# A change to a kernel

A Trainium2 kernel in raw Bass. Each change is traced through the code before it is run; then its result is given, and at the end why.

## The inputs

From the reference program:

~~~python
D_MODEL = 2048
BATCH = 1
SEQ = 256
DEPTH = 1
DEC_BATCH = 8
DEC_SEQ = 4
PAST_LEN = 2048
PAGE_SIZE = 128
RW_HEAD = 64
RW_WIDTH = D_MODEL // 2
RW_HEADS = RW_WIDTH // RW_HEAD
RW_DECAY_RANK = 64
RW_ICLR_RANK = 64
RW_COLS = 3 * RW_WIDTH + RW_DECAY_RANK + RW_ICLR_RANK
RW_SPLITS = (RW_WIDTH, 2 * RW_WIDTH, 3 * RW_WIDTH, 3 * RW_WIDTH + RW_DECAY_RANK)
GN_EPS = 64e-5
ML_HEADS = 4
ML_V_WIDTH = D_MODEL // 2
ML_QK_WIDTH = ML_V_WIDTH // 2
ML_DV = ML_V_WIDTH // ML_HEADS
ML_DQK = ML_QK_WIDTH // ML_HEADS
ML_CHUNK = 64
ML_COLS = 2 * ML_QK_WIDTH + 2 * ML_V_WIDTH + 2 * ML_HEADS
ML_SPLITS = (ML_QK_WIDTH, 2 * ML_QK_WIDTH, 2 * ML_QK_WIDTH + ML_V_WIDTH,
             2 * ML_QK_WIDTH + 2 * ML_V_WIDTH, 2 * ML_QK_WIDTH + 2 * ML_V_WIDTH + ML_HEADS)
POOL_WIDTH = D_MODEL // 2
POOL_WINDOWS = (2, 4, 8, 16)
POOL_GROUPS = len(POOL_WINDOWS)
POOL_GW = POOL_WIDTH // POOL_GROUPS
POOL_BUF = max(POOL_WINDOWS) - 1
N_BRANCH = 3
GATE_COLS = N_BRANCH * D_MODEL
~~~

The reference program's inputs, by name, type and shape:

~~~text
x_prompt: float32 [1, 256, 2048]
x_sample: float32 [8, 4, 2048]
cache_mem_k: float32 [1, 8, 256, 4, 128]
cache_mem_v: float32 [1, 8, 256, 4, 128]
state_rwkv_s: float32 [1, 8, 16, 64, 64]
state_rwkv_shift: float32 [1, 8, 3200]
state_mlstm_c: float32 [1, 8, 4, 128, 256]
state_mlstm_n: float32 [1, 8, 4, 128]
state_mlstm_m: float32 [1, 8, 4]
state_pool: float32 [1, 8, 15, 1024]
mem_prompt: float32 [1, 256, 2048]
g_mix: float32 [1, 2048]
w_in: float32 [1, 2048, 13448]
rw_mu: float32 [1, 3200]
rw_w0: float32 [1, 1024]
rw_w2: float32 [1, 64, 1024]
rw_a0: float32 [1, 1024]
rw_a2: float32 [1, 64, 1024]
rw_k_k: float32 [1, 1024]
rw_k_a: float32 [1, 1024]
rw_r_k: float32 [1, 1024]
rw_gn_w: float32 [1, 1024]
rw_gn_b: float32 [1, 1024]
ml_b_i: float32 [1, 4]
ml_b_f: float32 [1, 4]
ml_gn_w: float32 [1, 1024]
pool_w: float32 [1, 4, 256, 256]
pool_scale: float32 [1, 1024]
w_up_rwkv: float32 [1, 1024, 2048]
w_up_mlstm: float32 [1, 1024, 2048]
w_up_pool: float32 [1, 1024, 2048]
w_out: float32 [1, 2048, 2048]
g_xa: float32 [1, 2048]
g_mem: float32 [1, 2048]
xa_wq: float32 [1, 2048, 512]
xa_wk: float32 [1, 2048, 512]
xa_wv: float32 [1, 2048, 512]
xa_wo: float32 [1, 512, 2048]
g_moe: float32 [1, 2048]
moe_wr1: float32 [1, 2048, 4]
moe_br1: float32 [1, 4]
moe_wr2: float32 [1, 2048, 32]
moe_br2: float32 [1, 32]
moe_wg: float32 [1, 32, 2048, 256]
moe_wu: float32 [1, 32, 2048, 256]
moe_wd: float32 [1, 32, 256, 2048]
g_final: float32 [2048]
~~~

## The kernel

This version passes the check below. Parts that the changes do not touch are left out, as marked.

~~~python
from contextlib import ExitStack
import numpy as np
import concourse.bass as bass
from concourse import mybir
F32 = mybir.dt.float32
F32R = mybir.dt.float32r
ALU = mybir.AluOpType
ACT = mybir.ActivationFunctionType
AX = mybir.AxisListType
P = 128
D = 2048
KD = D // P
NPR = 256
NB, NL = 8, 4
NSM = NB * NL
T = NPR + NSM
HALF = D // 2
KH = HALF // P
RWT = 25
XW = 1 + NPR + NB * (1 + NL)
MLH, DQK, DV = 4, 128, 256
# ... lines 22 to 26 left out
XH = 4
WORK = 11680
FRONT = 11504
GATE_SLOT, UP_SLOT, OUT_SLOT = (1, 0), (2, 3), (1, 2, 0)
NE = 32
SLOT = 4096
# ... lines 33 to 35 left out
BLK = 32
# ... lines 37 to 50 left out
    ss, ts = s % NSM, t[:, :NSM]
# ... lines 52 to 65 left out
    at, o = {}, 0
    for n, a in c.items():
        at[n] = (o, o + a.shape[1])
        o += a.shape[1]
    return np.concatenate([a.astype(np.float32) for a in c.values()], 1), at
CONST, CONST_AT = constants()
# ... lines 72 to 78 left out
class Steps:
    def __init__(self, ctx, nc, name, steps):
        self.sem = ctx.enter_context(nc.semaphore(name))
        self.steps = list(steps)
        assert len(set(self.steps)) == len(self.steps)
        self.place = {s: n + 1 for n, s in enumerate(self.steps)}
        self.n = len(self.steps)
        self.next = 0
        self.lap = 0
    def at(self, step, i=0):
        return (i + self.lap) * self.n + self.place[step]
    def done(self, ins, step):
        assert self.steps[self.next % self.n] == step, (step, self.steps[self.next % self.n])
        self.next += 1
        ins.then_inc(self.sem, 1)
    def left_out(self, eng, step, i, count=1):
        assert self.steps[self.next % self.n] == step
        eng.wait_ge(self.sem, self.at(step, i) - 1)
        self.next += count
        eng.sem_inc(self.sem, count)
NPAST = RWT * NB + KH * NB * BUF
def program(nc, A, O):
    with ExitStack() as ctx:
        at = {}
        def sb(name, shape, c=ctx):
            at[name] = -(-nc.sbuf_base // 32) * 32
            return c.enter_context(nc.sbuf_tensor(name, shape, F32))
        def rounded(name, shape, over, words=0):
            return nc.alloc_sbuf_tensor_at(name, shape, F32R, offset=at[over] + 4 * words)
        def placed(name, shape, over, words=0):
            return nc.alloc_sbuf_tensor_at(name, shape, F32, offset=at[over] + 4 * words)
        def sem(name, c=ctx):
            return c.enter_context(nc.semaphore(name))
        const = sb("const", [P, CONST.shape[1]])
        param = sb("param", [P, NPARAM])
        ring = sb("ring", [P, 4, SLOT])
        xn = sb("xn", [P, KD, T])
        mrg = sb("mrg", [P, KD, T])
        ps = ctx.enter_context(nc.psum_tensor("ps", [P, 8, 512], F32))
        def K(name, rows=P, a=0, b=None, base=0):
            lo, hi = CONST_AT[name]
            return const[base:base + rows, lo + a:(hi if b is None else lo + b)]
        def par(name, i=0):
            if isinstance(i, int):
                return param[:, PARAM_AT[name] + i:PARAM_AT[name] + i + 1]
            return param[:, bass.ds(i + PARAM_AT[name], 1)]
        gate_slots, up_slots = [sem(f"gate_slot{s}") for s in range(2)], [sem(f"up_slot{s}") for s in range(2)]
# ... lines 126 to 131 left out
        with ExitStack() as mix:
            rwx = sb("rwx", [P, RWT, XW], mix)
            o_ml = sb("o_ml", [P, KH, T], mix)
            o_pool = sb("o_pool", [P, KH, T], mix)
# ... lines 136 to 145 stand in the diff
            early_in = sem("early_in")
            late = expert_places(locals())
# ... lines 148 to 150 left out
POOL_TILES, LORA, GIF, Q0, K0, V0, O0, RW0, TILES = 8, 8, 9, 10, 14, 18, 26, 34, 58
PLACES = (2, 2, 1, 1, 2)
def stage_front(nc, ctx0, A, O, env):
    ring, xn, mrg, ps, const, param, K, par, rwx, o_ml, o_pool, rounded, placed = (
        env[k] for k in "ring xn mrg ps const param K par rwx o_ml o_pool rounded placed".split())
    with ExitStack() as ctx:
# ... lines 157 to 163 stand in the diff
        poolx = placed("poolx", [P, KH, PW], "ring", 10240)
# ... lines 165 to 180 left out
        sq = placed("sq", [P, 2, T], "front", 7680 + T * 3)
# ... lines 182 to 187 left out
        gif = placed("gif", [8, T], "front", 10672)
        pout = placed("pout", [P, KH, 9, BUF], "o_ml")
# ... lines 190 to 195 stand in the diff
        x_in = [sem(f"f_x{n}") for n in range(4)]
        slot = [sem(f"f_slot{s}") for s in range(SLOTS)]
        first_w, first_high = [sem(f"f_first{n}") for n in range(3)] + [slot[0]], sem("f_firsth")
        squares, rooted, summed, variance, inverse = (sem(f"f_{n}") for n in "squares rooted summed var inverse".split())
        x_high, x_rest, w_high, w_low, high_used, tile_done, evac, carried = (
            sem(f"f_{n}") for n in "xh xl wh wl used tile evac carried".split())
# ... lines 202 to 207 stand in the diff
        pe_steps, dve_steps, act_steps, pool_steps = ["fg", "gt"] + heads("pool") + turned, [], [], []
        dve_steps = ["fx", "ig", "mn", "lf", "bcum", "g", "gmax", "M", "m", "wd", "wl"]
        act_steps = ["abs", "exp", "ln", "emt", "wprev", "ws", "gt"] + heads("pool") + turned
# ... lines 211 to 221 left out
        g_ = Steps(ctx, nc, "f_pool", pool_steps + ["pout", "ktm0", "ktm1", "gain", "y0", "o0", "ktm2", "y1", "o1", "ktm3", "y2", "o2", "y3"])
# ... lines 223 to 458 left out
        def _(act):
            fn = nc.scalar.activation
            def split(t):
                if t >= TILES:
                    return
                act.wait_ge(slot[t % SLOTS], 16 * (t // SLOTS + 1))
                if t >= 2:
                    act.wait_ge(w_low, t - 1)
                    act.wait_ge(high_used, t - 1)
                fn(high[:, t % 2, :, :], raw[:, t % SLOTS, :, :], ACT.Copy).then_inc(w_high, 1)
# ... lines 469 to 488 left out
            def square_of(h):
# ... lines 490 to 492 left out
                a.done(fn(sq[:, :, :], o_ml[:, 2 * h:2 * h + 2, :], ACT.Square), f"sq{h}")
# ... lines 494 to 499 stand in the diff
            act.wait_ge(loaded, 16)
            for n in range(4):
                act.wait_ge(x_in[n], 16)
                for k in range(4 * n, 4 * n + 4):
                    fn(x_h[:, k, :], x[:, k, :], ACT.Copy, scale=par("g_mix", k)).then_inc(x_high, 1)
                act.wait_ge(first_w[n], 16)
                fn(high[:, 0, 4 * n:4 * n + 4, :], raw[:, 0, 4 * n:4 * n + 4, :], ACT.Copy).then_inc(w_high if n == 3 else first_high, 1)
            for t in range(O0):
# ... lines 508 to 522 left out
                if GIF + 11 <= t < GIF + 15:
# ... lines 524 to 530 stand in the diff
            values(1)
            for h in H:
# ... lines 533 to 541 left out
                a.done(fn(cq[:, :], ps[0:NSM, 0, 0:DV], ACT.Copy), f"c{h}")
# ... lines 543 to 548 stand in the diff
                if h:
# ... lines 550 to 558 left out
                if h == MLH - 1:
                    square_of(h)
# ... lines 561 to 566 stand in the diff
        def _(dve):
            ts, tt, stt = nc.vector.tensor_scalar, nc.vector.tensor_tensor, nc.vector.scalar_tensor_tensor
            def rest(t):
                dve.wait_ge(w_high, t + 1)
                tt(w_rest[:, t % SLOTS, :, :], raw[:, t % SLOTS, :, :], high[:, t % 2, :, :], ALU.subtract).then_inc(w_low, 1)
            def evacuate(t):
                dve.wait_ge(tile_done, t + 1)
                if t == O0:
                    dve.wait_ge(q.sem, q.at("vt21"))
                scale = DQK ** -0.5 if K0 <= t < V0 else 1.0
                for o, lo, hi, by_seq in outputs(t):
                    n = 8 if t == GIF else P
                    src, by = ps[0:n, bank(t), lo:hi], rstd[0:n, lo:hi]
                    if by_seq:
                        src, by = bl(src), bl(by)
                    ins = stt(out=o, in0=src, scalar=scale, in1=by, op0=ALU.mult, op1=ALU.mult)
                ins.then_inc(evac, 1)
            def step(t):
                rest(t)
                evacuate(t - 1)
# ... lines 587 to 699 left out
            for h in H:
# ... lines 701 to 716 left out
                if h:
# ... lines 718 to 729 stand in the diff
# ... lines 730 to 741 left out
            for h in H:
                src = poolx[:, 2 * h:2 * h + 2, :]
# ... lines 744 to 773 left out
# ... lines 774 to 779 stand in the diff
                    pool.wait_ge(q.sem, q.at(f"dB{h - 1}"))
                g_.done(tt(ktm[:, :, :], kt[0:NSM, 2, :].unsqueeze(1).to_broadcast([NSM, NB, P]),
                           K("of_seq", NSM).unsqueeze(2).to_broadcast([NSM, NB, P]), ALU.mult), f"ktm{h}")
            def gated(h):
                pool.wait_ge(a.sem, a.at(f"sq{h}"))
                o = o_ml[:, 2 * h:2 * h + 2, :]
                g_.done(tt(o, o, mlu[:, 8 + 2 * h:10 + 2 * h, :], ALU.mult), f"y{h}")
            def finished(h):
# ... lines 788 to 793 stand in the diff
            for k in range(KH):
                ins = ts(mlu[:, 8 + k, :], mlu[:, 8 + k, :], par("ml_gn", k), None, ALU.mult)
            g_.done(ins, "gain")
            pool.wait_ge(g_.sem, g_.at("gain"))
            for h in H[:-1]:
                gated(h)
# ... lines 800 to 806 stand in the diff
    with ExitStack() as ctx:
# ... lines 808 to 813 stand in the diff
        dx = sb("dx", [P, XW])
# ... lines 815 to 821 stand in the diff
# ... lines 822 to 829 left out
        cen, ec, st0, st1 = sb("cen", [P, 2]), sb("ec", [P, 2]), sb("st0", [P, P]), sb("st1", [P, 64])
# ... lines 831 to 834 left out
        whole = ring[:, :, :].rearrange("p s n -> p (s n)")
        raw, w_up = (whole[:, lo:hi].rearrange("p (u k n) -> p u k n", u=2, n=P) for lo, hi in ((0, 4096), (6144, 8192)))
        w_rest, high = rounded("r_rest", [P, 2, KD, P], "ring"), rounded("r_high", [P, KD, P], "ring", 4096)
        x_h, x_old, x_new = env["x_h"], env["x_l"], env["x_new"]
        x_l, x_le = rounded("rx_low", [P, KD - 1, T], "ring", 8192), rounded("rx_low_end", [P, T], "x_low_end")
        low = lambda k: x_l[:, k, :] if k < KD - 1 else x_le[:, :]
        scratch = whole[:, 8192 + (KD - 1) * T:4 * SLOT]
        kkm = scratch[:, 0:1024].rearrange("p (h c x t) -> p h c x t", h=2, c=2, x=2)
        bbm = scratch[:, 1024:2048].rearrange("p (h c x t) -> p h c x t", h=2, c=2, x=2)
        um = scratch[:, 2048:2560].rearrange("p (j t) -> p j t", j=4)
# ... lines 845 to 850 stand in the diff
        seq = lambda x: x[:, NPR:T].rearrange("p (b l) -> p b l", l=NL)
        mixed = sem("w_mixed")
# ... lines 853 to 876 stand in the diff
        carrier = sem("w_carrier")
        block = ctx.enter_context(nc.Block())
        N = KH
# ... lines 880 to 884 left out
        def _(sp):
            def load_gate(name, i):
                n = ("00", "01", "10", "11").index(name)
                settled(sp)
                src = A["w_g1"][bass.ds(i, 1), n, :, :].rearrange("o p n -> (o p) n")
                sp.dma_start(raw[:, n % 2, :, :].rearrange("p k n -> p (k n)"), src).then_inc(gate_slots[n % 2], 16)
# ... lines 891 to 903 left out
            def store(i):
                sp.wait_ge(v.sem, v.at("s1", i))
                settled(sp)
                sp.dma_start(tile(O["rw_p"], i), st1[:, :]).then_inc(stp_out, 16)
                sp.wait_ge(v.sem, v.at("dsp", i))
                settled(sp)
                sp.dma_start(O["rw_s"][bass.ds(i, 1), :, :, :].rearrange("o p b v -> (o p) b v"), sts[:, :, :]).then_inc(st_out, 16)
# ... lines 911 to 914 left out
            with sp.Fori(0, N - 1) as i:
# ... lines 916 to 920 left out
                sp.wait_ge(q.sem, q.at("G11", i))
                load_gate("01", i + 1)
                stored(i)
                load_small(i + 1)
            load_own(N - 1)
            sp.wait_ge(q.sem, q.at("H11", N - 1))
            sp.dma_start(ring[:, GATE_SLOT[0], :], A["w_gate"][0, :, :]).then_inc(env["merge_slots"][GATE_SLOT[0]], 16)
            store(N - 1)
            sp.wait_ge(q.sem, q.at("G11", N - 1))
# ... lines 930 to 935 left out
        def _(pe):
            mm, ident = nc.tensor.matmul, K("ident")
            pe.sem_inc(q.sem, q.n)
            with pe.Fori(0, N) as i:
# ... lines 940 to 952 stand in the diff
                    if lo == 0:
                        pe.wait_ge(a.sem, a.at("h" + name[1:], i))
                        if name == "G00":
                            pe.wait_ge(xl_in, KD)
                            pe.wait_ge(v.sem, v.at("s11", i - 1))
                        elif name == "G01":
                            pe.wait_ge(a.sem, a.at("ys", i - 1))
                        else:
# ... lines 961 to 966 stand in the diff
                                q.done(ins, "H" + name[1:])
                            continue
                        if k == 0:
                            pe.wait_ge(v.sem, v.at("l" + name[1:], i))
                        ins = mm(o, w_rest[:, b, k, :], x_h[:, k, :], start=False, stop=(k == KD - 1))
# ... lines 972 to 979 stand in the diff
                q.done(mm(ps[:, 2, 0:T], wa[0:64, :], lora[0:64, :], start=True, stop=True), "z")
                q.done(mm(ps[:, 3, 0:T], wa[64:128, :], lora[64:128, :], start=True, stop=True), "a")
# ... lines 982 to 988 stand in the diff
# ... lines 989 to 997 left out
                for x in H:
                    for h in H:
                        b = 3 + 2 * x + h
                        if b == 5:
                            pe.wait_ge(a.sem, a.at("tr1", i))
# ... lines 1003 to 1010 left out
                        pe.wait_ge(a.sem, a.at("tr2", i))
# ... lines 1012 to 1019 left out
                    pe.wait_ge(g_.sem, g_.at("x1" if l == 1 else "x2", i))
# ... lines 1021 to 1053 left out
                filler("G10", 0, 17)
                forward(1)
# ... lines 1056 to 1083 stand in the diff
                    for g in range(2):
# ... lines 1085 to 1091 stand in the diff
                for j in range(4):
                    mm(ps[block_(1), 4, j * BLK:(j + 1) * BLK], uc[block_(1), j, :], zc[block_(1), j, :], start=True, stop=True)
                    for g in range(2):
# ... lines 1095 to 1114 stand in the diff
                    ins = mm(ps[:, 4, 64 * h:64 * h + 64], kkm[:, h, 0, 0, :], vt(0, h), start=True, stop=True)
# ... lines 1116 to 1122 left out
                pe.wait_ge(a.sem, a.at("gs", i))
                pe.wait_ge(v.sem, v.at("u6", i))
# ... lines 1125 to 1135 left out
                pe.wait_ge(a.sem, a.at("sas", i))
# ... lines 1137 to 1152 left out
                pe.wait_ge(v.sem, v.at("s0", i))
                q.done(mm(ps[:, 4, 0:P], kr[:, 0, P:NPR], st0[:, :], start=False, stop=True), "g1")
                filler("G11", 17, 24)
                pe.wait_ge(a.sem, a.at("g1", i))
# ... lines 1157 to 1163 left out
                pe.wait_ge(a.sem, a.at("sa1", i))
# ... lines 1165 to 1173 left out
                pe.wait_ge(g_.sem, g_.at("nx", i))
# ... lines 1175 to 1178 left out
                pe.wait_ge(v.sem, v.at("ysum", i))
# ... lines 1180 to 1182 left out
                pe.wait_ge(v.sem, v.at("s1", i))
                pe.wait_ge(a.sem, a.at("sq", i))
                q.done(mm(ps[:, 2, 0:T], K("heads"), csm, start=True, stop=True), "var")
        @block.scalar
        def _(act):
# ... lines 1188 to 1190 left out
            fn(lora[0:64, :], lora[0:64, :], ACT.Tanh).then_inc(mixed, 1)
# ... lines 1192 to 1198 stand in the diff
                        act.wait_ge(gate_slots[n % 2], i * 32 + 16 * (n // 2) + 16)
                        act.wait_ge(q.sem, q.at("H" + order[n - 1], i if n else i - 1))
# ... lines 1201 to 1210 stand in the diff
                a.done(fn(ekap, kk, ACT.Square), "kksq")
# ... lines 1212 to 1220 left out
                act.wait_ge(a.sem, a.at("ek", i))
# ... lines 1222 to 1226 left out
                for c in range(3):
# ... lines 1228 to 1231 left out
                    else:
# ... lines 1233 to 1238 stand in the diff
                        act.wait_ge(q.sem, q.at(f"t{l - 1}", i))
                    a.done(fn(zc, ps[:, 3:7, 0:BLK], ACT.Copy), f"z{l}")
                    if l == 3:
                        act.wait_ge(q.sem, q.at("sz1", i))
                        a.done(fn(sz, ps[upper, 7, 0:64].rearrange("p (h t) -> p h t", h=2), ACT.Copy), "sz1")
# ... lines 1244 to 1250 stand in the diff
                act.wait_ge(q.sem, q.at("z5", i))
                fn(zc[block_(1), :, :], ps[block_(1), 3, 0:P].rearrange("p (j t) -> p j t", j=4), ACT.Copy)
                a.done(fn(zc[block_(3), :, :], ps[block_(3), 5, 0:P].rearrange("p (j t) -> p j t", j=4), ACT.Copy), "z5")
                act.wait_ge(v.sem, v.at("ua", i))
# ... lines 1255 to 1257 left out
                act.wait_ge(q.sem, q.at("z6", i))
                a.done(fn(z6, ps[64:128, 3, 0:256].rearrange("p (j t) -> p j t", j=4), ACT.Copy), "z6")
                tanh("10")
                act.wait_ge(q.sem, q.at("gs", i))
                a.done(fn(rhs[:, 0, :], ps[:, 4, 0:P], ACT.Copy), "g0")
                act.wait_ge(q.sem, q.at("gs", i))
                a.done(fn(rhs[upper, 2, :], ps[upper, 4, P:2 * P], ACT.Copy), "gs")
                act.wait_ge(q.sem, q.at("sas", i))
# ... lines 1266 to 1282 stand in the diff
        @block.vector
        def _(dve):
# ... lines 1285 to 1301 left out
            mix_samples(rwx[:, 24, :], lora, par("mu", 24)).then_inc(mixed, 1)
            dve.wait_ge(mixed, 2)
            for n, (out, row) in enumerate(((k, 8), (r, 0))):
                tt(dx[:, 0:XW - 1], rwx[:, row, 0:XW - 1], rwx[:, row, 1:XW], ALU.subtract).then_inc(dxd, 1)
                dve.wait_ge(dxd, 2 + 2 * n)
                mix(rwx[:, row, :], out, par("mu", row)).then_inc(dxd, 1)
                dve.wait_ge(dxd, 3 + 2 * n)
            ts(kk, k, par("k_k", 0), None, ALU.mult).then_inc(dxd, 1)
            dve.wait_ge(dxd, 6)
            with dve.Fori(0, N) as i:
                W = lambda s: dve.wait_ge(v.sem, v.at(s, i))
                WQ = lambda s: dve.wait_ge(q.sem, q.at(s, i))
                WA = lambda s: dve.wait_ge(a.sem, a.at(s, i))
                i2 = i * 2
# ... lines 1316 to 1321 stand in the diff
                        v.done(ins, "l" + name)
# ... lines 1323 to 1359 left out
                        dve.wait_ge(g_.sem, g_.at("m0", i) if d else g_.at("m1", i - 1))
# ... lines 1361 to 1432 left out
                dve.wait_ge(g_.sem, g_.at("sx0", i))
# ... lines 1434 to 1457 left out
                rest("11", 0, 8)
# ... lines 1459 to 1470 stand in the diff
                v.done(ins, "s1a")
# ... lines 1472 to 1495 left out
        def _(pool):
# ... lines 1497 to 1503 left out
            nc.gpsimd.memset(tm64[:, :, :], 0.0).then_inc(cleared, 1)
# ... lines 1505 to 1512 stand in the diff
                    g_.done(tt(sxm[:, l, :, :], sk[upper, :, 0, :],
                               K(f"seq_level{LEVELS[l]}", NSM, base=NSM).unsqueeze(1).to_broadcast([NSM, 2, NSM]), ALU.mult), f"sx{l}")
                pool.wait_ge(v.sem, v.at("sk1", i))
                pool.wait_ge(g_.sem, g_.at("x1", i))
                sample_level(0)
                pool.wait_ge(g_.sem, g_.at("sx0", i))
                g_.done(tt(xm[:, 2:NIN, :, :], bc[:, :, :].unsqueeze(1).to_broadcast([P, NIN - 2, 4, BLK]),
                           level(2, NIN - 2).unsqueeze(2).to_broadcast([P, NIN - 2, 4, BLK]), ALU.mult), "x2")
# ... lines 1521 to 1534 stand in the diff
def of_own_seq(x):
    return x.rearrange("p (b n) -> p b n", n=NSM + NL)[:, :, 0:NL]
def cross_places(env):
    placed, rounded = env["placed"], env["rounded"]
# ... lines 1539 to 1545 left out
def expert_places(env):
    placed, rounded = env["placed"], env["rounded"]
# ... lines 1548 to 1554 left out
def load_half(sp, A, env, n, j, u, to=None, done=None):
    src = A["w_egu"][bass.ds(j, 1), n, :, :] if n < 4 else A["w_ed"][bass.ds(j, 1), n - 4, :, :]
    src = src.rearrange("o p n -> (o p) n")
# ... lines 1558 to 1560 left out
    ring, xn, mrg, ps, const, K, par, rwx, rounded, placed = (
        env[k] for k in "ring xn mrg ps const K par rwx rounded placed".split())
# ... lines 1563 to 1568 left out
        sem = lambda n: ctx.enter_context(nc.semaphore(n))
        gate, up = placed("gate", [P, 2, T], "work", 4096), placed("up", [P, 2, T], "work", 4672)
        x_h, x_l, rstd = env["x_h"], env["x_new"], env["rstd"]
# ... lines 1572 to 1575 left out
        rest = places["rest"]
# ... lines 1577 to 1583 left out
        N, TILES = KH // 2, KD + 3 * XH
# ... lines 1585 to 1678 left out
            def turn(i, first, last):
                for d in range(4):
                    pe.wait_ge(wh, i * 4 + d + 1)
                    pe.wait_ge(v.sem, v.at(f"s{d - 2}", i) if d >= 2 else v.at(f"s{d + 2}", i - 1))
                    q.done(product(d % 2, KD, wide_h[:, d % 2], gate_cols(rest, d), x_h, x_l, w_used,
                                   (wl, i * 4 + d + 1)), f"G{d}")
                    pe.wait_ge(uh, i * 4 + d + 1)
                    pe.wait_ge(v.sem, v.at(f"u{d - 2}", i) if d >= 2 else v.at(f"u{d + 2}", i - 1))
                    q.done(product(2 + d % 2, KH, half_h[:, d % 2], up_cols(rest, d), r_h, r_l, u_used, (ul, i * 4 + d + 1),
                                   (rh, rl) if first and d == 0 else None), f"U{d}")
# ... lines 1689 to 1736 left out
            def turn(i, first, last):
                for d in range(4):
                    if not (last and d == 3):
                        split_gate(d + 1, i)
                        split_up(d + 1, i)
                    else:
                        split_out(0)
                    act.wait_ge(v.sem, v.at(f"s{d}", i))
                    a.done(nc.scalar.activation(gate[:, d % 2, :], gate[:, d % 2, :], ACT.Sigmoid), f"G{d}")
# ... lines 1746 to 1797 left out
            def turn(i, first, last):
                for d in range(4):
                    if not (last and d == 3):
                        rest_gate(d + 1, i)
                        rest_up(d + 1, i)
                    else:
                        rest_out(0)
                    dve.wait_ge(q.sem, q.at(f"G{d}", i))
                    v.done(tt(gate[:, d % 2, :], ps[:, d % 2, 0:T], rstd[:, :], ALU.mult), f"s{d}")
                    dve.wait_ge(q.sem, q.at(f"U{d}", i))
                    dve.wait_ge(a.sem, a.at(f"G{d}", i))
                    dve.wait_ge(v.sem, v.at(f"m{d - 2}", i) if d >= 2 else v.at(f"m{d + 2}", i - 1))
                    v.done(tt(up[:, d % 2, :], gate[:, d % 2, :], ps[:, 2 + d % 2, 0:T], ALU.mult), f"u{d}")
                    dve.wait_ge(v.sem, v.at(f"u{d}", i))
                    m = mrg[:, bass.ds(i * 4 + d, 1), :].rearrange("p o t -> p (o t)")
                    v.done(stt(out=m, in0=m, scalar=0.5, in1=up[:, d % 2, :], op0=ALU.mult, op1=ALU.add), f"m{d}")
# ... lines 1814 to 1892 left out
def stage_cross(nc, ctx0, A, O, env):
    ring, res, ps, const, K, rounded, placed = (env[k] for k in "ring xn ps const K rounded placed".split())
# ... lines 1895 to 1897 left out
    par = env["par"]
    with ExitStack() as ctx:
# ... lines 1900 to 1904 left out
        rest = env["cross"]["rest"]
        scale = float(P) ** -0.5
        order = [(h, c) for h in range(XH) for c in range(2)]
        order.insert(4, None)
        cleared, squared = ctx.enter_context(nc.semaphore("x_cleared")), ctx.enter_context(nc.semaphore("x_squared"))
        J = range(9)
# ... lines 1911 to 1913 left out
        pe_steps = ["s0", "s1"] + sum([ahead("s", j) + [f"t{j}"] + ([f"o{j - 1}"] if j else []) + (["seen"] if j == 6 else []) for j in J], []) + ["o8"]
# ... lines 1915 to 2052 left out
            def split(n):
                act.wait_ge(caches[f"wo{n // 2}"], 16)
                if n >= 2:
                    act.wait_ge(q.sem, q.at(f"w{4 * (n - 2) + 3}"))
                a.done(fn(high_of(n), block_of(ring, n), ACT.Copy), f"h{n}")
# ... lines 2058 to 2127 left out
def stage_moe(nc, ctx0, A, O, env):
    ring, res, ps, const, K, par, placed, rounded = (env[k] for k in "ring xn ps const K par placed rounded".split())
# ... lines 2130 to 2133 left out
    with ExitStack() as ctx:
        sem = lambda n: ctx.enter_context(nc.semaphore(n))
        sb = lambda n, s, t=F32: ctx.enter_context(nc.sbuf_tensor(n, s, t))
# ... lines 2137 to 2145 left out
        sq, inv = placed("f_sq", [P, 8, T], "work", 8192), placed("f_inv", [P, T], "work", 10496)
# ... lines 2147 to 2158 left out
        y_low, scattered, last, f_square, f_summed, scaled = (
            sem(f"e_{n}") for n in ("ylow", "scattered", "last", "fsq", "fsum", "fgain"))
# ... lines 2161 to 2168 left out
        pe_steps = ["t", "u0"] + [f"s{k}" for k in range(KH)] + ["u1"] + [f"s{k}" for k in range(KH, KD)]
# ... lines 2170 to 2326 left out
                pe.wait_ge(ar.sem, ar.at("g0"))
# ... lines 2328 to 2331 left out
                pe.wait_ge(ar.sem, ar.at("g1"))
# ... lines 2333 to 2347 left out
                pe.wait_ge(a.sem, a.at("x1", i - 1))
# ... lines 2349 to 2351 left out
                pe.wait_ge(a.sem, a.at("x2", i - 1))
# ... lines 2353 to 2490 left out
            dve.wait_ge(ar.sem, ar.at("root"))
# ... lines 2492 to 2678 left out
            np.ascontiguousarray(m[:, NPR + NL - 1::NL].T)[None], pool[None, 1:9])
# ... lines 2680 to 2686 stand in the diff
    program(nc, A, O)
    r = run_bass_kernel_spmd(nc, [{f"in_{n}": a for n, a in arrays.items()}], core_ids=[0])
    return give_back({n: r.results[0][f"out_{n}"] for n in OUTS})
~~~

## The check

Each version is built for the chip and then run in the instruction-level simulator with its race detector on. The run must end, and the outputs must be finite and agree with the reference within bounds. A version can fail by a data race, a semaphore race, a deadlock, NaN or inf, wrong values, a read of memory that it has not written, or a refusal by the build. The simulator fills memory that was never written with NaN and refuses most reads of bytes that still belong to an earlier tile. The race detector takes semaphore waits and drains, with what follows from them, as order. Queue order serves between TensorE's matmuls and transposes, except in the row-tile case below; on another engine it does not order a compute instruction's write after an earlier compute instruction's read, whatever the distance. It also counts as data races, when nothing orders them, two engines on one PSUM bank and 32-partition quadrant, reads included; two matmuls from different row tiles of one tiling mode into one bank and quadrant; and two Pool instructions in which different Q7 cores both read or both write the same 16 partitions, the cores being counted from each operand's start partition. A wait on an engine's compute instruction covers its earlier compute instructions. Most reads of SBUF or PSUM bytes last written under another tensor's name are refused, padding included.

## Change 1, to the kernel above

~~~diff
--- before.py
+++ after.py
@@ -136,10 +136,14 @@
             rstd = sb("rstd", [P, T], mix)
             x_h, x_l = rounded("x_high", [P, KD, T], "xn"), rounded("x_rest", [P, KD, T], "mrg")
             x_new = rounded("x_rest_late", [P, KD, T], "o_ml")
-            with ExitStack() as c:
-                front = sb("front", [P, FRONT], c)
-                stage_front(nc, ctx, A, O, locals())
-            stage_rwkv(nc, ctx, A, O, locals())
+            with ExitStack() as split:
+                sb("o_room", [P, 2 * KH, T], split)
+                o_h, o_l = rounded("o_high", [P, 2 * KH, T], "o_room"), rounded("o_rest", [P, 2 * KH, T], "o_ml")
+                with ExitStack() as c:
+                    front = sb("front", [P, FRONT], c)
+                    up_h, up_rest = rounded("up_high", [P, KH, P], "front"), rounded("up_rest", [P, 2, KH, P], "ring", 6144)
+                    stage_front(nc, ctx, A, O, locals())
+                stage_rwkv(nc, ctx, A, O, locals())
             work = sb("work", [P, WORK], mix)
             cross = cross_places(locals())
             half_h = sb("half_h", [P, SLOT], mix)
@@ -157,7 +161,7 @@
         sem = lambda n: ctx.enter_context(nc.semaphore(n))
         H = range(MLH)
         SUM_AFTER, SLOTS = 4, 3
-        x_h, x_l = env["x_h"], env["x_l"]
+        x_h, x_l, o_h, o_l, up_h, up_rest = (env[n] for n in "x_h x_l o_h o_l up_h up_rest".split())
         raw, w_rest = placed("w_raw", [P, SLOTS, KD, P], "ring"), rounded("w_rest", [P, SLOTS, KD, P], "ring")
         high = rounded("w_high", [P, 2, KD, P], "ring", 6144)
         cst = placed("cst", [P, 2, NB, DV], "ring", 10240)
@@ -190,6 +194,7 @@
         n_in = small[:, 0:32].rearrange("p (h b) -> p h b", h=MLH)
         b_i, b_f, m_prev = small[0:4, 32:33], small[0:4, 33:34], small[0:4, 34:42]
         whole = ring[:, :, :].rearrange("p s n -> p (s n)")
+        up_raw = whole[:, 6144:7168].rearrange("p (k n) -> p k n", n=P)
         seq = lambda a: a[:, NPR:T].rearrange("p (b l) -> p b l", l=NL)
         bl = lambda a: a.rearrange("p (b l) -> p b l", l=NL)
         loaded, past, constants_in, small_in, pool_w = (sem(f"f_{n}") for n in "loaded past const small poolw".split())
@@ -202,6 +207,7 @@
         c_in = [sem(f"f_c{i}") for i in range(2)]
         c_out = [sem(f"f_co{i}") for i in range(2)]
         cp_out, qz_zero = sem("f_cpo"), sem("f_qz")
+        o_high, up_high = sem("f_ohigh"), sem("f_uphigh")
         stored, pool_out, scanned, shifted = sem("f_stored"), sem("f_poolout"), sem("f_inner"), sem("f_shifted")
         heads = lambda *steps: [f"{s}{h}" for h in H for s in steps]
         turned = [f"vt{c}{e}" for e in range(2) for c in range(3)]
@@ -494,6 +500,9 @@
             def root_of(h):
                 act.wait_ge(v.sem, v.at(f"v{h}"))
                 a.done(fn(mean[h][:, :], mean[h][:, :], ACT.Sqrt), f"root{h}")
+            def outcome_high(h):
+                act.wait_ge(*((g_.sem, g_.at(f"o{h}")) if h < MLH - 1 else (v.sem, v.at("o3"))))
+                fn(o_h[:, 2 * h:2 * h + 2, :], o_ml[:, 2 * h:2 * h + 2, :], ACT.Copy).then_inc(o_high, 1)
             def splits(h, place):
                 for t in tiles_at(h, place):
                     split(t + 1)
@@ -524,7 +533,9 @@
                     h = t - GIF - 11
                     act.wait_ge(q.sem, q.at(f"pool{h}"))
                     for e in range(2):
-                        ins = fn(o_pool[:, 2 * h + e, :], ps[:, 4 + e, 0:T], ACT.Copy, scale=par("pool_scale", 2 * h + e))
+                        by = par("pool_scale", 2 * h + e)
+                        fn(o_pool[:, 2 * h + e, :], ps[:, 4 + e, 0:T], ACT.Copy, scale=by)
+                        ins = fn(o_h[:, KH + 2 * h + e, :], ps[:, 4 + e, 0:T], ACT.Copy, scale=by)
                     a.done(ins, f"pool{h}")
                 if t == O0 - 1:
                     values(0)
@@ -543,6 +554,8 @@
                 act.wait_ge(q.sem, q.at(f"n{h}"))
                 a.done(fn(dn[:, :], ps[:, 1, 0:T], ACT.Abs), f"abs{h}")
                 splits(h, 1)
+                if h >= 2:
+                    outcome_high(h - 2)
                 if h:
                     square_of(h - 1)
                 act.wait_ge(q.sem, q.at(f"u{h}"))
@@ -561,6 +574,11 @@
                 splits(h, 4)
                 if h == MLH - 1:
                     root_of(h)
+            outcome_high(MLH - 2)
+            outcome_high(MLH - 1)
+            act.wait_ge(env["up_slots"][0], 16)
+            act.wait_ge(q.sem, q.at(f"dB{MLH - 1}"))
+            fn(up_h[:, :, :], up_raw, ACT.Copy).then_inc(up_high, 1)
             act.wait_ge(evac, TILES)
             fn(sout[:, :, :], rwx[:, :, NPR:XW:5], ACT.Copy).then_inc(shifted, 1)
         @block.vector
@@ -718,12 +736,15 @@
                     inverse_of(h - 1)
                 if h == MLH - 1:
                     variance_of(h)
-                step(t + 7)
+                if h < MLH - 1:
+                    step(t + 7)
+            rest(TILES - 1)
             inverse_of(MLH - 1)
-            evacuate(TILES - 1)
+            evacuate(TILES - 2)
             dve.wait_ge(g_.sem, g_.at(f"y{MLH - 1}"))
             dve.wait_ge(v.sem, v.at(f"rs{MLH - 1}"))
             v.done(finish(tt, MLH - 1), "o3")
+            evacuate(TILES - 1)
         @block.gpsimd
         def _(pool):
             tt, ts = nc.gpsimd.tensor_tensor, nc.gpsimd.tensor_scalar
@@ -774,6 +795,7 @@
             g_.done(ins, "pout")
             pool.wait_ge(a.sem, a.at(f"pool{MLH - 1}"))
             nc.gpsimd.memset(qz[:, :], 0.0).then_inc(qz_zero, 1)
+            tt(o_l[:, KH:2 * KH, :], o_pool[:, :, :], o_h[:, KH:2 * KH, :], ALU.subtract)
             def by_sequence(h):
                 pool.wait_ge(v.sem, v.at(f"k{h}"))
                 if h:
@@ -788,6 +810,9 @@
                 pool.wait_ge(g_.sem, g_.at(f"y{h}"))
                 pool.wait_ge(v.sem, v.at(f"rs{h}"))
                 g_.done(finish(tt, h), f"o{h}")
+            def outcome_rest(h):
+                pool.wait_ge(o_high, h + 1)
+                tt(o_l[:, 2 * h:2 * h + 2, :], o_ml[:, 2 * h:2 * h + 2, :], o_h[:, 2 * h:2 * h + 2, :], ALU.subtract)
             by_sequence(0)
             by_sequence(1)
             pool.wait_ge(a.sem, a.at("sig"))
@@ -800,7 +825,13 @@
                 finished(h)
                 if h + 2 < MLH:
                     by_sequence(h + 2)
+                if h:
+                    outcome_rest(h - 1)
             gated(MLH - 1)
+            outcome_rest(MLH - 2)
+            outcome_rest(MLH - 1)
+            pool.wait_ge(up_high, 1)
+            tt(up_rest[:, 0, :, :], up_raw, up_h[:, :, :], ALU.subtract)
 def stage_rwkv(nc, ctx0, A, O, env):
     ring, xn, mrg, ps, const, param, K, par, rwx, o_ml, o_pool, rounded, placed = (
         env[k] for k in "ring xn mrg ps const param K par rwx o_ml o_pool rounded placed".split())
@@ -808,6 +839,8 @@
         sem = lambda n: ctx.enter_context(nc.semaphore(n))
         sb = lambda n, s: ctx.enter_context(nc.sbuf_tensor(n, s, F32))
         H = range(2)
+        sb("up_room", [P, KH, P])
+        up_h, up_rest, o_h, o_l = (env[n] for n in ("up_h", "up_rest", "o_h", "o_l"))
         f = sb("f", [P, 11, T])
         r, k, v_, kk, sg, csm, a_, er, ek, ekap, rkk = (f[:, j, :] for j in range(11))
         kr, kb = sb("kr", [P, 2, T]), sb("kb", [P, 2, T])
@@ -815,7 +848,6 @@
         wa = sb("wa", [P, P])
         tok = sb("tok", [P, 3, 3 * P])
         xm = sb("xm", [P, NIN, 4, BLK])
-        bc = sb("bc", [P, 4, BLK])
         tm64 = sb("tm64", [P, 4, 64])
         rhs = sb("rhs", [P, 3, P])
         nsa = sb("nsa", [P, 3, P])
@@ -845,6 +877,7 @@
         tc, uc, zc = (scratch[:, 2560 + 128 * n:2688 + 128 * n].rearrange("p (j t) -> p j t", j=4) for n in range(3))
         flat = lambda x: x.rearrange("p j t -> p (j t)")
         wtmp = scratch[0:64, 2944:3456]
+        bc = scratch[:, 3456:3584].rearrange("p (j t) -> p j t", j=4)
         z6 = scratch[64:128, 2944:3200].rearrange("p (j t) -> p j t", j=4)
         gate = scratch[:, 3584:3584 + T]
         block_ = lambda n: slice(BLK * n, BLK * n + BLK)
@@ -853,24 +886,24 @@
         gate_slots, up_slots = env["gate_slots"], env["up_slots"]
         xl_in, xl_out = sem("w_xlin"), sem("w_xlout")
         wa_in, st_in, st_out, stp_out = sem("w_wa"), sem("w_stin"), sem("w_stout"), sem("w_stp")
-        pe_steps = ["U00", "z", "a", "ss", "H00", "G00", "U01", "H01", "G01", "tr0", "tr1", "tr2"]
+        pe_steps = ["V00", "U00", "V01", "z", "a", "ss", "H00", "G00", "U01", "H01", "G01", "tr0", "tr1", "tr2"]
         pe_steps += [f"bk{x}{h}" for x in H for h in H] + ["sk0", "sk1"]
-        pe_steps += ["z1", "ub1", "w0", "w1", "t1", "H10", "z2", "ub2", "t2", "sz0", "z3", "ub3", "t3", "sz1", "U10", "z4", "ub4", "t4", "su1",
-                     "G10", "z5", "u5", "z6", "u6", "U11"]
+        pe_steps += ["z1", "ub1", "w0", "w1", "t1", "z2", "ub2", "t2", "sz0", "z3", "ub3", "V10", "H10", "t3", "sz1", "z4", "ub4", "G10",
+                     "t4", "su1", "U10", "z5", "u5", "z6", "V11", "u6", "U11"]
         pe_steps += ["g0", "gs", "sa0", "sas", "y0", "s0", "ys", "g1", "sa1", "y1", "s1", "H11", "ds", "mean", "bonus", "G11", "var"]
         q = Steps(ctx, nc, "w_pe", pe_steps)
         dve_steps = ["dx_v", "us_v", "sg", "a", "cs", "cen", "csc", "csm", "ssm", "l00",
                      "rec", "kk", "s00", "kap", "rt", "b", "bt", "m00", "l01", "ka", "kp", "kt", "rkk", "s01", "m01"]
         dve_steps += [f"bk{x}{h}" for x in H for h in H] + ["bc", "x0", "xt", "t0", "sk0", "sk1"]
         dve_steps += ["ub1", "t1", "wm0", "w0", "ub2", "wm1", "w1", "t2", "su0", "st0", "ub3", "l10", "t3", "dx_k", "us_k", "ub4", "kkr", "t4",
-                      "ua", "su1", "dx_r", "us_r", "s10", "t5", "u5", "u6", "m10", "l11"]
-        dve_steps += ["s0", "s1a", "s1", "ysum", "ds", "d", "dsp", "s11", "ve", "m11", "grec", "y", "bon", "o"]
+                      "ua", "su1", "dx_r", "us_r", "s10", "t5", "u5", "u6", "m10"]
+        dve_steps += ["s0", "l11", "s1a", "s1", "ysum", "ds", "d", "dsp", "s11", "ve", "m11", "grec", "y", "bon", "o"]
         v = Steps(ctx, nc, "w_dve", dve_steps)
-        act_steps = ["h00", "kksq", "tz", "ta", "root", "h01", "ek", "er", "ekap", "ec", "G00", "G01", "tr0", "tr1", "tr2", "h10"]
-        act_steps += ["z1", "z2", "z3", "sz1", "z4", "h11", "td", "z5", "ud", "z6", "G10"]
-        act_steps += ["g0", "gs", "sa0", "sas", "g1", "sa1", "ys", "sq", "G11", "groot"]
+        act_steps = ["j01", "h00", "kksq", "tz", "ta", "root", "h01", "ek", "er", "ekap", "ec", "G00", "G01", "tr0", "tr1", "tr2", "h10", "j10"]
+        act_steps += ["z1", "z2", "z3", "sz1", "h11", "z4", "j11", "td", "z5", "ud", "z6", "G10"]
+        act_steps += ["g0", "gs", "sa0", "sas", "i11", "g1", "sa1", "ys", "j00", "sq", "G11", "groot"]
         a = Steps(ctx, nc, "w_act", act_steps)
-        g_ = Steps(ctx, nc, "w_pool", ["x1", "sx0", "x2", "sx1", "m0", "nx", "m1"])
+        g_ = Steps(ctx, nc, "w_pool", ["r01", "x1", "sx0", "x2", "sx1", "r10", "m0", "r11", "nx", "r00", "m1"])
         for s_ in (q, v, a, g_):
             s_.lap = 1
         dxd, cleared = sem("w_dx"), sem("w_cleared")
@@ -940,13 +973,22 @@
                 def filler(name, lo, hi):
                     kind, d, b = name[0], int(name[1]), int(name[2])
                     if kind == "U":
+                        of = i - 1 if name == "U00" else i
                         if lo == 0:
-                            pe.wait_ge(up_slots[b], i * 32 + 16 * d + 16)
+                            pe.wait_ge(a.sem, a.at("j" + name[1:], of))
                             pe.wait_ge(v.sem, v.at(f"m1{b}", i - 1) if d == 0 else v.at(("wm0", "su1")[b], i))
+                        o = ps[:, (1, 7)[b], 0:T]
                         for t in range(lo, hi):
-                            src = (o_ml, o_pool)[b]
-                            ins = mm(ps[:, (1, 7)[b], 0:T], w_up[:, b, t, :], src[:, t, :], start=(t == 0), stop=(t == KH - 1))
-                        if hi == KH:
+                            k = t // 2 if t < 2 * KH else t - 2 * KH
+                            if t < 2 * KH:
+                                ins = mm(o, up_h[:, k, :], (o_h, o_l)[t % 2][:, KH * b + k, :], start=(t == 0), stop=False)
+                                if t == 2 * KH - 1:
+                                    q.done(ins, "V" + name[1:])
+                                continue
+                            if k == 0:
+                                pe.wait_ge(g_.sem, g_.at("r" + name[1:], of))
+                            ins = mm(o, up_rest[:, b, k, :], o_h[:, KH * b + k, :], start=False, stop=(k == KH - 1))
+                        if hi == 3 * KH:
                             q.done(ins, name)
                         return
                     o = ps[:, 6 if name == "G01" else 0, 0:T]
@@ -961,6 +1003,8 @@
                             pe.wait_ge(v.sem, v.at({"G10": "s00", "G11": "s10"}[name], i))
                     for t in range(lo, hi):
                         k = t // 2 if t < 2 * KD else t - 2 * KD
+                        if name == "G11" and t == KD:
+                            pe.wait_ge(a.sem, a.at("i11", i))
                         if t < 2 * KD:
                             ins = mm(o, high[:, k, :], low(k) if t % 2 else x_h[:, k, :], start=(t == 0), stop=False)
                             if t == 2 * KD - 1:
@@ -972,8 +1016,8 @@
                     if hi == 3 * KD:
                         q.done(ins, name)
                 hs = lambda h: slice(64 * h, 64 * h + 64)
-                filler("U00", 0, 8)
-                filler("U01", 0, 4)
+                filler("U00", 0, 24)
+                filler("U01", 0, 20)
                 pe.wait_ge(mixed, 3)
                 pe.wait_ge(wa_in, i * 16 + 16)
                 pe.wait_ge(v.sem, v.at("o", i - 1))
@@ -982,7 +1026,7 @@
                 pe.wait_ge(a.sem, a.at("kksq", i))
                 q.done(mm(ps[:, 4, 0:T], K("heads"), ekap, start=True, stop=True), "ss")
                 filler("G00", 0, 48)
-                filler("U01", 4, 8)
+                filler("U01", 20, 24)
                 filler("G01", 0, 48)
                 pe.wait_ge(v.sem, v.at("kt", i))
                 for c in range(3):
@@ -1056,28 +1100,30 @@
                 decayed_states()
                 filler("G10", 17, 22)
                 back(1)
-                filler("G10", 22, 32)
+                filler("G10", 22, 31)
                 forward(2)
-                filler("U10", 0, 2)
+                filler("U10", 0, 7)
                 back(2)
                 pe.wait_ge(v.sem, v.at("wm1", i))
                 pe.wait_ge(g_.sem, g_.at("sx0", i))
                 sample("sz0", lambda h: sxm[:, 0, h, :], lambda h: ident_s)
-                filler("U10", 2, 4)
+                filler("U10", 7, 14)
                 forward(3)
-                filler("U10", 4, 6)
+                filler("U10", 14, 16)
+                filler("G10", 31, 36)
                 back(3)
                 pe.wait_ge(g_.sem, g_.at("sx1", i))
                 pe.wait_ge(v.sem, v.at("st0", i))
                 sample("sz1", lambda h: sxm[:, 1, h, :], lambda h: st_[:, h, :])
-                filler("U10", 6, 8)
+                filler("G10", 36, 43)
                 forward(4)
-                filler("G10", 32, 40)
+                filler("G10", 43, 48)
+                filler("U10", 16, 18)
                 back(4)
                 pe.wait_ge(a.sem, a.at("sz1", i))
                 pe.wait_ge(v.sem, v.at("w1", i))
                 sample("su1", lambda h: sz[:, h, :], lambda h: su[:, h, :])
-                filler("G10", 40, 48)
+                filler("U10", 18, 24)
                 pe.wait_ge(v.sem, v.at("t4", i))
                 settled(pe)
                 for j in range(4):
@@ -1085,7 +1131,7 @@
                         ins = mm(ps[block_(2 * g + 1), 3 + 2 * g, j * BLK:(j + 1) * BLK], bbm[block_(2 * g), j // 2, j % 2, 0, block_(2 * g + 1)],
                                  tc[block_(2 * g), j, :], start=True, stop=True)
                 q.done(ins, "z5")
-                filler("U11", 0, 2)
+                filler("U11", 0, 6)
                 pe.wait_ge(a.sem, a.at("z5", i))
                 pe.wait_ge(v.sem, v.at("ua", i))
                 settled(pe)
@@ -1095,20 +1141,20 @@
                         ins = mm(ps[block_(2 * g), 4 + 2 * g, j * BLK:(j + 1) * BLK], zc[block_(2 * g + 1), j, :], uc[block_(2 * g + 1), j, :],
                                  start=True, stop=True)
                 q.done(ins, "u5")
-                filler("U11", 2, 4)
+                filler("U11", 6, 12)
                 pe.wait_ge(a.sem, a.at("td", i))
                 pe.wait_ge(v.sem, v.at("u5", i))
                 settled(pe)
                 for j in range(4):
                     ins = mm(ps[64:128, 3, j * 64:(j + 1) * 64], bbm[0:64, j // 2, j % 2, 0, 64:128], tm64[0:64, j, :], start=True, stop=True)
                 q.done(ins, "z6")
-                filler("U11", 4, 6)
+                filler("U11", 12, 18)
                 pe.wait_ge(a.sem, a.at("z6", i))
                 settled(pe)
                 for j in range(4):
                     ins = mm(ps[0:64, 5, j * 64:(j + 1) * 64], z6[:, j, :], um[64:128, j, 64:128], start=True, stop=True)
                 q.done(ins, "u6")
-                filler("U11", 6, 8)
+                filler("U11", 18, 24)
                 vt = lambda c, h, n=P: tok[0:n, c, 64 * h:64 * h + 64]
                 pe.wait_ge(v.sem, v.at("su1", i))
                 for h in H:
@@ -1192,7 +1238,7 @@
             for k in range(0, KD, 2):
                 fn(low(k), x_old[:, k, :], ACT.Copy).then_inc(xl_in, 1)
             order = ["00", "01", "10", "11"]
-            with act.Fori(0, N) as i:
+            def turn(i, last=False):
                 def split(name, lo=0, hi=KD):
                     n = order.index(name)
                     if lo == 0:
@@ -1201,10 +1247,19 @@
                         act.wait_ge(v.sem, v.at("l" + order[n - 1], i if n else i - 1))
                     ins = fn(high[:, lo:hi, :], raw[:, n % 2, lo:hi, :], ACT.Copy)
                     if hi == KD:
+                        a.done(ins, ("i" if lo else "h") + name)
+                    else:
                         a.done(ins, "h" + name)
+                def up(name, of):
+                    n = order.index(name)
+                    act.wait_ge(up_slots[n % 2], of * 32 + 16 * (n // 2) + 16)
+                    act.wait_ge(q.sem, q.at("V" + order[n - 1], i))
+                    act.wait_ge(g_.sem, g_.at("r" + order[n - 1], i - 1 if n == 1 else i))
+                    a.done(fn(up_h[:, :, :], w_up[:, n % 2, :, :], ACT.Copy), "j" + name)
                 def tanh(name):
                     act.wait_ge(v.sem, v.at("s" + name, i))
                     a.done(fn(gate, gate, ACT.Tanh, scale=0.5), "G" + name)
+                up("01", i)
                 split("00")
                 act.wait_ge(dxd, 6)
                 act.wait_ge(v.sem, v.at("o", i - 1))
@@ -1233,6 +1288,7 @@
                         fn(tok[0:NSM, 2, 0:P], ps[0:NSM, 2, 0:P], ACT.Copy)
                         a.done(fn(tok[0:2 * NSM, 2, P:2 * P], ps[0:2 * NSM, 2, P:2 * P], ACT.Copy), "tr2")
                 split("10")
+                up("10", i)
                 for l in range(1, 5):
                     act.wait_ge(q.sem, q.at(f"z{l}", i))
                     if l > 1:
@@ -1244,7 +1300,7 @@
                     if l == 3:
                         split("11", 0, 8)
                     if l == 4:
-                        split("11", 8, 16)
+                        up("11", i)
                 act.wait_ge(v.sem, v.at("t4", i))
                 fn(tm64[block_(0), :, 0:BLK], tc[block_(0), :, :], ACT.Copy)
                 a.done(fn(tm64[block_(1), :, BLK:2 * BLK], tc[block_(1), :, :], ACT.Copy), "td")
@@ -1266,17 +1322,25 @@
                 a.done(fn(nsa[:, 0, :], ps[:, 5, 0:P], ACT.Copy, scale=-1.0), "sa0")
                 act.wait_ge(q.sem, q.at("sas", i))
                 a.done(fn(tok[upper, 2, 0:P], ps[upper, 5, P:2 * P], ACT.Copy, scale=-1.0), "sas")
+                split("11", 8, 16)
                 act.wait_ge(q.sem, q.at("g1", i))
                 a.done(fn(rhs[:, 1, :], ps[:, 4, 0:P], ACT.Copy), "g1")
                 act.wait_ge(q.sem, q.at("sa1", i))
                 a.done(fn(nsa[:, 1, :], ps[:, 4, P:2 * P], ACT.Copy, scale=-1.0), "sa1")
                 act.wait_ge(q.sem, q.at("y1", i))
                 a.done(fn(sg, ps[:, 6, 0:T], ACT.Copy), "ys")
+                if last:
+                    a.left_out(act, "j00", i)
+                else:
+                    up("00", i + 1)
                 act.wait_ge(v.sem, v.at("d", i))
                 a.done(fn(csm, ekap, ACT.Square), "sq")
                 tanh("11")
                 act.wait_ge(v.sem, v.at("ve", i))
                 a.done(fn(ek, ek, ACT.Sqrt), "groot")
+            with act.Fori(0, N - 1) as i:
+                turn(i)
+            turn(N - 1, last=True)
             act.wait_ge(q.sem, q.at("U11", N - 1))
             for k in range(0, 10):
                 fn(x_new[:, k, :], low(k), ACT.Copy).then_inc(xl_out, 1)
@@ -1316,6 +1380,8 @@
                 def rest(name, lo, hi):
                     if lo == 0:
                         WA("h" + name)
+                    elif name == "11":
+                        WA("i11")
                     b = int(name[1])
                     ins = tt(w_rest[:, b, lo:hi, :], raw[:, b, lo:hi, :], high[:, lo:hi, :], ALU.subtract)
                     if hi == KD:
@@ -1459,12 +1525,12 @@
                 WQ("u6")
                 v.done(ts(um[0:64, :, 64:128], j4(ps[0:64, 5, 0:256]), -1.0, None, ALU.mult), "u6")
                 merge(1, 0)
-                rest("11", 8, 16)
                 WQ("s0")
                 halves = [slice(64 * h, 64 * h + 64) for h in H]
                 for o in halves:
                     ins = ts(st0[o, o], ps[o, 2, 0:64], er[o, P - 1:P], ec[o, 1:2], ALU.mult, ALU.mult)
                 v.done(ins, "s0")
+                rest("11", 8, 16)
                 WQ("s1")
                 for o in halves:
                     ins = tt(st1[o, :], ps[o, 2, 0:64], st0[o, o], ALU.add)
@@ -1505,8 +1571,13 @@
             pool.wait_ge(cleared, 1)
             for k in range(1, KD, 2):
                 nc.gpsimd.tensor_copy(low(k), x_old[:, k, :]).then_inc(xl_in, 1)
-            with pool.Fori(0, N) as i:
+            def turn(i, last=False):
                 level = lambda l, n: K("level_c")[:, l * BLK:(l + n) * BLK].rearrange("p (l t) -> p l t", l=n)
+                def rest(name):
+                    b = int(name[1])
+                    g_.done(tt(up_rest[:, b, :, :], w_up[:, b, :, :], up_h[:, :, :], ALU.subtract), "r" + name)
+                pool.wait_ge(a.sem, a.at("j01", i))
+                rest("01")
                 pool.wait_ge(v.sem, v.at("bc", i))
                 g_.done(tt(xm[:, 1, :, :], bc[:, :, :], level(1, 1).to_broadcast([P, 4, BLK]), ALU.mult), "x1")
                 def sample_level(l):
@@ -1521,14 +1592,26 @@
                 pool.wait_ge(g_.sem, g_.at("x2", i))
                 sample_level(1)
                 pool.wait_ge(g_.sem, g_.at("sx1", i))
+                pool.wait_ge(a.sem, a.at("j10", i))
+                rest("10")
                 pool.wait_ge(v.sem, v.at("m01", i))
                 m = mrg[:, bass.ds(i * 2, 1), :].rearrange("p o t -> p (o t)")
                 g_.done(tt(m, m, gtmp[:, :], ALU.add), "m0")
+                pool.wait_ge(a.sem, a.at("j11", i))
+                rest("11")
                 pool.wait_ge(a.sem, a.at("sas", i))
                 g_.done(spread(vnx[:, :, :], tok[0:2 * NSM, 2, 0:P]), "nx")
+                if last:
+                    g_.left_out(pool, "r00", i)
+                else:
+                    pool.wait_ge(a.sem, a.at("j00", i))
+                    rest("00")
                 pool.wait_ge(v.sem, v.at("m11", i))
                 m = mrg[:, bass.ds(i * 2 + 1, 1), :].rearrange("p o t -> p (o t)")
                 g_.done(tt(m, m, gtmp[:, :], ALU.add), "m1")
+            with pool.Fori(0, N - 1) as i:
+                turn(i)
+            turn(N - 1, last=True)
             pool.wait_ge(q.sem, q.at("U11", N - 1))
             for k in range(10, KD):
                 nc.gpsimd.tensor_copy(x_new[:, k, :], low(k)).then_inc(xl_out, 1)
@@ -2680,7 +2763,7 @@
 def kernel(**inputs):
     import concourse.bacc as bacc
     from concourse.bass_utils import run_bass_kernel_spmd
-    nc = bacc.Bacc("TRN2", target_bir_lowering=False, num_devices=1, dynamic_dma_scratch_size=1024)
+    nc = bacc.Bacc("TRN2", target_bir_lowering=False, num_devices=1, dynamic_dma_scratch_size=256)
     arrays = lay_out(inputs)
     A = {n: nc.dram_tensor(f"in_{n}", a.shape, F32, kind="ExternalInput").ap() for n, a in arrays.items()}
     O = {n: nc.dram_tensor(f"out_{n}", s, F32, kind="ExternalOutput").ap() for n, s in OUTS.items()}
~~~

### Trace

1. The diff, hunk by hunk.
   - Scopes: `o_room` (16·288 words) holds `o_h`. `o_l` overlays `o_ml`/`o_pool`. `up_h` overlays `front`, and `up_rest` overlays ring words 6144–8191.
   - Front: `up_raw`, semaphores `o_high` and `up_high`, new Act copies and Pool subtracts, DVE tail reordered (`rest`, `evacuate`).
   - rwkv places: `up_room`; `bc` moves to ring scratch 3456:3584.
   - Step lists: V.., j.., r.., i11 added; `l11` moves behind `s0`.
   - PE: U fillers grow to 24 products, G10 and U10 are re-cut, and G11 waits on `i11` at t=16.
   - Act: `turn`, `up`, split 11 in two halves. DVE: second half of `rest("11")` moves after `s0`. Pool: `rest` r.., with a peeled last turn.
   - DMA scratch goes from 1024 to 256.

2. Is `o_l` over `o_ml` legal by name? `o_room` is 18,432 bytes per partition. `o_ml` and `o_pool` are allocated back to back, each KH·T = 2304 words (9216 bytes, a multiple of 32), so 16·288 words cover exactly both. Pool writes all 16 rows as `o_l`: rows 8–15 in one instruction, rows 0–7 by `outcome_rest(0..3)`. PE reads `o_l` under that name. The total cannot be formed because NPARAM, the constants and rwkv's widths are not all printed.

3. `up_h` across the scope change. `front` is freed and `o_room` remains, so `sb("up_room", [P, KH, P])`, first in the stage, takes the same base and 1024 words. Nothing writes `up_room`. The front writes `up_h` after `up_slots[0]` reaches 16 and `dB3`. Which front tensors still lie in the first 1024 words is not printed.

4. Front order of the outcome splits. Act runs `outcome_high(0)` at h=2, (1) at h=3, then (2) and (3), so `o_high` counts 1 to 4 in head order, and Pool waits `h + 1`. Circular? Act at h=2 waits `o0`. Pool needs `sq0` (Act, h=1) and `rs0` (DVE, h=1) for it. At h=3 Act waits `o1`, needing `sq1` (Act h=2) and `rs1` (DVE h=2). Pool's `outcome_rest(0)` comes after `by_sequence(3)`, so the ktm step it owes is not held back. `o3` is made by DVE after `y3`, and Act waits `v.at("o3")` for it. No cycle in the printed lines.

5. DVE tail in the front. Heads 0–2 still run `step(t + 7)`; for head 3 it becomes `rest(57)`, `inverse_of(3)`, `evacuate(56)`, `o3`, `evacuate(57)`. Every tile is still evacuated once, in order, so `evac` ends at 58 as Act's `evac, TILES` requires.

6. PE step order against the list. U00 0–24 gives V00 (t=15), U00; U01 0–20 gives V01; then z, a, ss, H00, G00, U01, H01, G01. Later: z1, ub1, w0, w1, t1, z2, ub2, t2, sz0, z3, ub3, then U10 14–16 gives V10, and G10 31–36 gives H10 at t=31. Then t3, sz1, z4, ub4, G10 at 48, t4, su1, U10, z5, u5, z6, V11 (t=15 in 12–18), u6, U11. This equals the new list, so the asserts hold.

7. Act order: j01, h00 … h10, j10, z1, z2, z3, sz1, h11, z4, j11 … sas, i11, g1, sa1, ys, j00, sq. `split("11", 0, 8)` reports h11 and `split("11", 8, 16)` reports i11, because lo is nonzero. The last turn replaces j00 by `left_out`, and Pool does the same with r00. Both match.

8. First and later waits on the split. At i=0 `q.at("V00", 0)` is n+1, after the first U00 phase; `g_.at("r00", -1)` is at most n, covered by an opening lap increment like PE's `pe.sem_inc(q.sem, q.n)` (those of Act and Pool are not printed). `up("10")` waits V01 and r01, `up("11")` waits V10 and r10, `up("00", i+1)` waits V11 and r11. So `up_h` is never overwritten before both its PE and Pool readers finish.

9. Does j00 hang Act? It waits for the next `up_slots[0]` load. PE's G11 depends on i11 and l11, not on `sq`, which only `var` needs, so SP's `G11` wait can be met. The SP lines that load `w_up` are left out.

10. `bc` at scratch 3456:3584: `wtmp` ends at 3456, `z6` at 3200, and `gate` begins at 3584. Disjoint, and DVE writes it before Pool's x1.

11. The moved `rest("11", 8, 16)`. It executes `tt(w_rest…, raw…, high[:, 8:16, :], ALU.subtract)` and reports `l11`. Before, it stood ahead of `s0`; now it follows `v.done(ins, "s0")`. Which waits relied on the old place? `s0` is awaited by PE (`pe.wait_ge(v.sem, v.at("s0", i))`) ahead of g1, sa1, s1 and H11. So formerly PE's H11 implied that DVE had finished l11. Now `s0` says nothing of l11.

12. Who uses H11 as proof that `high` is free? SP, at the end: `sp.wait_ge(q.sem, q.at("H11", N - 1))` and at once `sp.dma_start(ring[:, GATE_SLOT[0], :], A["w_gate"][0, :, :])`. GATE_SLOT[0] is 1, so it writes ring words 4096–8191. `high` is `rounded("r_high", [P, KD, P], "ring", 4096)`, words 4096–6143; its blocks 8–15 are words 5120–6143. The DMA therefore overwrites bytes that DVE's l11 reads.

13. Does H11 imply l11 by another path? H11 is reported at t=31 of G11. Its filler waits: h11 at lo=0, `s10` from DVE (before l11), and i11 at t=16 (an Act step; DVE's l11 also waits for it and comes after). The l11 wait sits at `if k == 0: pe.wait_ge(v.sem, v.at("l" + name[1:], i))`, reached at t=32, after H11. Other printed PE waits between g1 and H11 are Act's g1 and sa1 and perhaps Pool's `nx`, which depends on Act's sas. `ysum` and `s1`, DVE steps after l11, are awaited for mean and var, behind H11 in the list. Lines 1157–1163, 1165–1173 and 1175–1178 are hidden and could hold a later DVE wait, but s1a and s1 themselves wait for PE's s1, and none is needed for ring slot 1.

14. Could SP be ordered otherwise? Before this DMA come only `load_own(N - 1)`, whose body is not printed and which loads lap N−1's own operands, and the H11 wait. `store(N - 1)`, with its `s1` wait, stands after the DMA. The Trainium skill (DMA page) says DMA engines do not wait on semaphores and any wait happens on the issuing sequencer, so this H11 wait is the printed guard. In the looped laps the raw gate loads do not touch `high`, and Act's next `split("00")` waits `l11`; the gap is in the last lap only.

15. Weight. The space total, the hidden SP loads and the G11 pieces up to t=17 are unsettled, since a piece reaching t=16 ahead of `sas` would deadlock PE with Act. The printed lines leave DVE's read of `high[:, 8:16]` in lap N−1 unordered with SP's write of ring slot 1. A detector working from waits would be expected to report that whatever the timing. The forecast is a data race there.

Verdict before the run: it fails with a data race (chance of passing: 27 in 100).

### Result

The version failed with a data race.

~~~text
RaceCondition: Single-core race (core 0)
WRITE(ring) without proper synchronization with prior op READ(r_high_4650) which is DVE instruction #1030, but this WRITE is only synchronized with DVE instructions through #1029. The current op is SDMA packets on HWDGE queue of SP (qSPDynamicHW) engines 0,1,2,3,4,5,6,7,8,9,10,11,12,13,14,15 (#180 on engine 0).
Prior Instruction I-6406 : DVE TensorTensor wait:S[w_act]>=R[DVE_tmp_6403] out=[dt.float32r@r_rest_4649_set+3072:[[4096, 128], [1, 1024]]] in=[dt.float32@ring_set+3072:[[16384, 128], [1, 1024]], dt.float32r@r_high_4650_set+1024:[[2048, 128], [1, 1024]]] op=AluOpType.subtract  update:S[w_dve]++1
Current Instruction I-4796 :  SP DMACopy wait:S[w_pe]>=571 out=[dt.float32@ring_set+4096:[[16384, 128], [1, 4096]]] in=[dt.float32@in_w_gate_set:[[4096, 128], [1, 4096]]] queue=qSPDynamicHW mode=Copy oob_is_err=True cce_op=AluOpType.bypass single_packet=False ant_dge_precooked=True  update:S[merge_slot1]+=16
~~~

## Trying a fix

Steps 11 to 14 found this. DVE #1030, reading r_high plus 1024 words, is the moved half of l11; #1029 is s0. SP's write of ring 4096 waits only for w_pe, 571, the last lap's H11. SP itself must wait for l11.

~~~diff
--- before.py
+++ after.py
@@ -957,4 +957,5 @@
                 load_small(i + 1)
             load_own(N - 1)
+            sp.wait_ge(v.sem, v.at("l11", N - 1))
             sp.wait_ge(q.sem, q.at("H11", N - 1))
             sp.dma_start(ring[:, GATE_SLOT[0], :], A["w_gate"][0, :, :]).then_inc(env["merge_slots"][GATE_SLOT[0]], 16)
~~~

The new wait orders DVE's read of high[:, 8:16] before SP's write, and H11 still covers PE's reads. No cycle shows: l11 needs s0 and i11, and neither needs the gate load for the next stage or the stores after it. No space or step count changes. The run stopped at this race, so a later one, perhaps at a load among the lines left out, may have been hidden; that is the main risk. Chance of passing: 85 in 100.

The patched version passed the check.

The run confirms that the missing order was SP's on `l11` and that no later fault was hidden; the patched version was not run on a chip. The wait cures the fault and keeps the moved `rest("11", 8, 16)`. SP need not wait on `l11` itself, as the try says. Issuing the load after `store(N - 1)` would order it too, because that waits for DVE's `s1`, a later step than `l11`. So would issuing it after SP's printed wait for `G11`, whose last products wait for `l11`. Neither of these was run.

## Why change 1 failed

The rule, from the check, is that semaphore waits and drains, with what follows from them, order SP's DMA against DVE. Before the change the read stood ahead of `s0`, which PE awaited before `g1`, so `H11` covered it too.

A chip would be exposed as well. The Trainium skill's architecture page says that engines run in parallel and synchronise only through semaphores, so a late `rest` could subtract overwritten words and spoil `w_rest` for `G11`.

The trace in hindsight. Steps 11 to 13 decided it, and they hold. Steps 13 to 15 rested partly on left-out lines: PE's waits between `g1` and `H11`, and the body of `load_own`. The race shows that none of them orders `l11` before the DMA. The pass of the patched version also settles the doubts of step 15 over space and over a `G11` piece meeting `i11` too early.

To carry over. When a reader is moved past the step that others wait on, list every later overwrite of its operands that relied on that step, final-lap prefetches included, and check that each is still ordered after the reader, by a wait on it or on a later compute step of its engine, or by a chain of waits and drains.
